# A change to a kernel

A Trainium2 kernel in raw Bass. Each change is traced through the code before it is run; then its result is given, and at the end why.

## The inputs

From the reference program:

~~~python
D_MODEL = 1024
BATCH = 1
SEQ = 512
DEPTH = 1
CHUNK = 64
N_META = 16
Q_BLOCK = 128
EPS = 1e-6
GLA_HEADS = 4
GLA_DK = 64
GLA_DV = 128
GLA_GATE_RANK = 16
GLA_TAU = 16.0
GLA_QK = GLA_HEADS * GLA_DK
GLA_VW = GLA_HEADS * GLA_DV
MLA_HEADS = 4
MLA_Q_RANK = 256
MLA_KV_RANK = 128
MLA_NOPE = 128
MLA_ROPE = 64
MLA_V = 128
MLA_OUT = MLA_HEADS * MLA_V
ROPE_BASE = 10000.0
D_MIX = GLA_VW + MLA_OUT
IN_WIDTHS = (GLA_QK, GLA_QK, GLA_VW, GLA_VW, GLA_GATE_RANK, MLA_Q_RANK, MLA_KV_RANK, MLA_ROPE)
D_IN = sum(IN_WIDTHS)
N_GROUPS = 8
EXPERTS_PER_GROUP = 8
N_EXPERTS = N_GROUPS * EXPERTS_PER_GROUP
TOP_K = 2
D_EXPERT = 512
MOE_BLOCK = 128
HG_HEADS = 8
HG_DK = 64
HG_DV = 64
HG_WIDTH = HG_HEADS * HG_DK
CONV_WIDTH = 512
CONV_K = 3
N_BRANCH = 2
PEER_HEADS = 8
PEER_NKEYS = 128
PEER_N = PEER_NKEYS * PEER_NKEYS
PEER_QDIM = 256
PEER_HALF = PEER_QDIM // 2
PEER_TOPK = 16
PEER_BLOCK = 128
IN_SPLITS = [HG_WIDTH] * 4 + [CONV_WIDTH] * 3 + [N_BRANCH * D_MODEL]
def setup_inputs(seed=0):
    out = dict(first_inputs(seed))
    for name, value in second_inputs(seed + 1).items():
        if name != "x":
            out[name + "_2"] = value
    return out
def setup_inputs(seed=0):
    import zlib
    import numpy as np
    out = dict(_drawn_inputs(seed))
    spreads = {}
    factors = {'mla_q_norm': 4.65,
     'mla_kv_norm': 3.791,
     'router_group_b': 11.61,
     'router_expert_b': 12.656,
     'hg_lb_logits_2': 4.142,
     'hg_out_norm_g_2': 12.171,
     'norm_final_g_2': 23.859,
     'gla_b_a': 3.236,
     'gla_out_norm': 6.238,
     'ffn_norm': 3.574,
     'norm_ffn_g_2': 10.805}
    for name, (base, spread) in spreads.items():
        noise = np.random.default_rng([zlib.crc32(name.encode()), seed]).standard_normal(out[name].shape)
        drawn = base * np.exp(spread * noise) if base else spread * noise
        out[name] = __import__('jax').numpy.asarray(drawn.astype(out[name].dtype))
    for name, factor in factors.items():
        out[name] = (out[name] * factor).astype(out[name].dtype)
    return out
~~~

## The kernel

This version passes the check below. Parts that the changes do not touch are left out, as marked.

~~~python
from contextlib import ExitStack
import numpy as np
import concourse.bass as bass
from concourse import mybir
F32 = mybir.dt.float32
U32 = mybir.dt.uint32
I32 = mybir.dt.int32
ACT = mybir.ActivationFunctionType
ALU = mybir.AluOpType
AX = mybir.AxisListType
P = 128
D = 1024
KD = D // P
SEQ = 512
META = 16
L = META + SEQ
NT = SEQ // P
EPS = 1e-6
CHUNK = 64
MAIN = slice(META, L)
PIECES = (slice(0, META), MAIN)
GLA_H, GLA_DK, GLA_DV, GLA_TAU, GATE_RANK = 4, 64, 128, 16.0, 16
MLA_H, NOPE, ROPE, MLA_V = 4, 128, 64, 128
N_GROUPS, PER_GROUP, D_EXPERT = 8, 8, 512
N_EXPERTS = N_GROUPS * PER_GROUP
KE = D_EXPERT // P
SLOTS = 64
SPILL = (2 * SEQ - 1) // SLOTS
MOE_BLOCKS = N_EXPERTS + SPILL + 1
HG_H, HG_D = 8, 64
# ... lines 31 to 37 stand in the diff
    at = 0
    for name, width in names:
        VEC[name] = slice(at, at + width)
        at += width
    return at
VEC_W = _vec([("mix", KD), ("ffn", KD), ("final", KD), ("mix2", KD), ("ffn2", KD), ("final2", KD),
              ("qn", 2), ("kvn", 1), ("gla_out", GLA_H), ("b_a", 2), ("hg_out", KH),
              ("lb0", KH), ("lb1", KH), ("conv", 3 * KH)])
class Chain:
    def __init__(self, engine, sem):
        self.engine, self.sem, self.n = engine, sem, 0
    def __call__(self, instruction):
        self.n += 1
        instruction.then_inc(self.sem, 1)
        self.engine.wait_ge(self.sem, self.n)
class Core:
    def __init__(self, nc, stack):
        self.nc, self.stack = nc, stack
        self.psum = stack.enter_context(nc.psum_tensor("psum", [P, 8, 512], F32))
        self.sems = []
    def sem(self, name):
        self.sems.append(self.nc.alloc_semaphore(name=name))
        return self.sems[-1]
    def lasting(self, name):
# ... lines 62 to 66 left out
    def sb(self, name, shape, dt=F32):
        return self.stack.enter_context(self.nc.sbuf_tensor("sb_" + name, shape, dt))
    def stage(self, name):
        return Stage(self, name)
class Stage:
    def __init__(self, core, name):
        self.core, self.name = core, name
# ... lines 74 to 78 left out
    def sb(self, name, shape, dt=F32):
        return self.stack.enter_context(self.core.nc.sbuf_tensor(f"{self.name}_{name}", shape, dt))
    def sem(self, name):
        return self.core.sem(f"{self.name}_{name}")
def norm(core, name, src, dst, gain, dim, pieces=(slice(0, SEQ),)):
    nc, ps = core.nc, core.psum
    nk = src.shape[1]
    width = src.shape[2]
    with core.stage(name) as st:
        sq = st.sb("sq", [P, nk, width])
        mean = st.sb("mean", [P, width])
        inv = st.sb("inv", [P, width])
        rs = st.sb("rs", [P, width])
        sq_ready, ss_ready = st.sem("sq"), st.sem("ss")
        inv_ready, rs_ready, own = st.sem("inv"), st.sem("rs"), st.sem("own")
        with nc.Block() as block:
            @block.scalar
            def _(act):
                for k in range(nk):
                    act.activation(sq[:, k], src[:, k], ACT.Square).then_inc(sq_ready, 1)
# ... lines 99 to 109 left out
            def _(dve):
# ... lines 111 to 115 left out
                dve.reciprocal(inv[:], mean[:]).then_inc(inv_ready, 1)
# ... lines 117 to 120 left out
U = 4
class Weights:
    def __init__(self, core):
        self.tiles = core.sb("tiles", [P, U, KD, P])
        self.rows = core.sb("rows", [P, KD, 512])
        self.ready = [core.lasting(f"tiles{u}") for u in range(U)]
        self.summed = [core.lasting(f"summed{u}") for u in range(U)]
        self.rows_ready, self.rows_free = core.lasting("rows"), core.lasting("rows_free")
        self.turns, self.loads = 0, 0
def first_tiles(core, sp, w):
    nk = w.shape[2]
    for u in range(U):
        if core.w.turns:
            sp.wait_ge(core.w.summed[u], core.w.turns)
        sp.dma_start(core.w.tiles[:, u, 0:nk], w[u]).then_inc(core.w.ready[u], 16)
def rows_ahead(core, sp, w):
    if core.w.loads:
        sp.wait_ge(core.w.rows_free, core.w.loads)
    sp.dma_start(core.w.rows[:], w).then_inc(core.w.rows_ready, 16)
    core.w.loads += 1
def project(core, name, w, rhs, n_tiles, pieces, finish, on_vector=False, following=None):
    nc, ps = core.nc, core.psum
    nk = rhs.shape[1]
    turns, done = n_tiles // U, core.w.turns
    wb, w_ready, summed = core.w.tiles, core.w.ready, core.w.summed
    assert n_tiles % U == 0
    core.w.turns += turns
    with core.stage(name) as st:
        out_free = [st.sem(f"free{u}") for u in range(U)]
        with nc.Block() as block:
            @block.sync
            def _(sp):
                with sp.Fori(0, turns - 1) as t:
                    for u in range(U):
                        sp.wait_ge(summed[u], t + (done + 1))
                        sp.dma_start(wb[:, u, 0:nk], w[t * U + (U + u)]).then_inc(w_ready[u], 16)
                if following is not None:
                    first_tiles(core, sp, following)
            @block.tensor
            def _(pe):
                with pe.Fori(0, turns) as t:
                    for u in range(U):
                        pe.wait_ge(w_ready[u], 16 * t + (16 * done + 16))
                        pe.wait_ge(out_free[u], t)
                        for b, c in enumerate(pieces):
                            for k in range(nk):
                                last = nc.tensor.matmul(ps[:, u + 4 * b, 0:c.stop - c.start], wb[:, u, k],
                                                        rhs[:, k, c], start=k == 0, stop=k == nk - 1)
                        last.then_inc(summed[u], 1)
            def empty(engine):
                with engine.Fori(0, turns) as t:
                    for u in range(U):
                        engine.wait_ge(summed[u], t + (done + 1))
                        for b, c in enumerate(pieces):
                            last = finish(engine, t * U + u, ps[:, u + 4 * b, 0:c.stop - c.start], c)
                        last.then_inc(out_free[u], 1)
            if on_vector:
                @block.vector
                def _(dve):
                    empty(dve)
            else:
                @block.scalar
                def _(act):
                    empty(act)
def setup(core, A):
    nc = core.nc
    core.h = core.sb("h", [P, KD, L])
    core.ones = core.sb("ones", [P, P])
    core.ident = core.sb("ident", [P, P])
    core.vec = core.sb("vec", [P, VEC_W])
    loaded = core.sem("setup_loaded")
    with nc.Block() as block:
        @block.sync
        def _(sp):
            sp.dma_start(core.h[:], A["xT"]).then_inc(loaded, 16)
            first_tiles(core, sp, A["w_in"])
            sp.dma_start(core.vec[:], A["vectors"]).then_inc(loaded, 16)
            sp.dma_start(core.ident[:], A["ident"]).then_inc(loaded, 16)
            rows_ahead(core, sp, A["w_v"])
            sp.wait_ge(loaded, 48)
# ... lines 201 to 203 left out
def by_token(core, name, w, xn, out, tiles, extra=None, ahead=None):
    nc, ps = core.nc, core.psum
    nk, width = w.shape[1], w.shape[2]
    wb, loads = core.w.rows, core.w.loads
    with core.stage(name) as st:
        extra_ready, summed = st.sem("w"), st.sem("sum")
# ... lines 210 to 212 left out
        with nc.Block() as block:
# ... lines 214 to 220 left out
            def _(pe):
                pe.wait_ge(core.w.rows_ready, 16 * loads)
                for i, c0, n in tiles:
# ... lines 224 to 226 left out
                    last.then_inc(summed, 1)
                if extra:
# ... lines 229 to 233 left out
                    last.then_inc(summed, 1)
            @block.scalar
            def _(act):
                for j, (i, c0, n) in enumerate(tiles):
                    act.wait_ge(summed, j + 1)
                    last = act.activation(out[0:n, i], ps[0:n, i, 0:width], ACT.Copy)
                last.then_inc(core.w.rows_free, 1)
                if extra:
                    act.wait_ge(summed, len(tiles) + 1)
                    for b, c in enumerate(extra[2]):
                        act.activation(extra[1][:, c], ps[0:m, 6 + b, 0:c.stop - c.start], ACT.Copy)
def gla(core, A, zT, v, a_low, y, consts, loaded, ahead):
    nc, ps, vec, ident = core.nc, core.psum, core.vec, core.ident
    PAIRS, NC = 2, SEQ // CHUNK
    with core.stage("gla") as st:
# ... lines 249 to 255 left out
        gate_ps, lsig, decay = st.sem("gate"), st.sem("lsig"), st.sem("decay")
        acts, dves, logit_ready = st.sem("acts"), st.sem("dves"), st.sem("logit")
        b_ready, e_ready, k_ready = st.sem("b"), st.sem("e"), st.sem("k")
        kt_ps, kt_ready, u_ps, state_ready = st.sem("ktps"), st.sem("kt"), st.sem("u"), st.sem("state")
        s_ps, s_ready, o_ps = st.sem("sps"), st.sem("s"), st.sem("o")
        sq_ready, ss_ps, rs_ready, inv_ready, silu_ready = (
            st.sem(n) for n in ("sq", "ss", "rs", "inv", "silu"))
# ... lines 263 to 265 left out
        with nc.Block() as block:
# ... lines 267 to 270 left out
            def _(pe):
                pe.wait_ge(loaded, 48)
# ... lines 273 to 285 left out
                for p in range(PAIRS):
                    if p:
                        pe.wait_ge(state_ready, p)
                    for j in range(NC):
                        if j == 0:
                            rows, tile = slice(0, META), NT
                        else:
                            rows, tile = slice(CHUNK * ((j - 1) % 2), CHUNK * ((j - 1) % 2) + CHUNK), (j - 1) // 2
# ... lines 294 to 297 left out
                for i in range(NT):
# ... lines 299 to 305 left out
                    last.then_inc(s_ps, 1)
# ... lines 307 to 323 left out
            def _(act):
# ... lines 325 to 332 left out
                act.activation(ed[:], t1[:], ACT.Exp, scale=1.0 / GLA_TAU).then_inc(e_ready, 1)
                act.activation(zT[:, 4:8], zT[:, 4:8], ACT.Silu).then_inc(silu_ready, 1)
                act.wait_ge(k_ready, 1)
                for h in range(GLA_H):
                    act.wait_ge(o_ps, h + 1)
                    act.activation(t1[:, h // 2, 0:SEQ] if h % 2 == 0 else t2[:, h // 2, 0:SEQ],
                                   ps[:, h], ACT.Square).then_inc(sq_ready, 1)
# ... lines 340 to 345 left out
            def _(dve):
                step = Chain(dve, dves)
                dve.wait_ge(gate_ps, 1)
                for p in range(PAIRS):
                    for j, c in enumerate(PIECES):
                        dve.tensor_scalar(kd[:, p, c], ps[:, 2 * p + j, 0:c.stop - c.start],
                                          vec[:, VEC["b_a"]][:, p:p + 1], None, ALU.add).then_inc(logit_ready, 1)
# ... lines 353 to 366 left out
                dve.sem_inc(b_ready, 1)
# ... lines 368 to 372 left out
                dve.sem_inc(k_ready, 1)
# ... lines 374 to 377 left out
                dve.sem_inc(kt_ready, 1)
                for p in range(PAIRS):
                    dve.wait_ge(u_ps, p + 1)
                    step(dve.tensor_copy(state[:, p, 0], update_at(0)))
                    for j in range(1, NC):
                        end = META + j * CHUNK - 1
# ... lines 384 to 394 left out
                for h in range(GLA_H):
                    mean = (b if h % 2 == 0 else ls)[:, h // 2, 0:SEQ]
# ... lines 397 to 407 left out
def mla(core, A, zT, y, consts, loaded):
    nc, ps, vec, ident = core.nc, core.psum, core.vec, core.ident
    SCALE = float(NOPE + ROPE) ** -0.5
    with core.stage("mla") as st:
# ... lines 412 to 420 left out
        q_ps, q_out, k_ps, k_out, v_ps, v_out = (st.sem(n) for n in ("qp", "qo", "kp", "ko", "vp", "vo"))
        r_ps, dves = st.sem("rp"), st.sem("dv")
# ... lines 423 to 480 left out
        stat = st.sb("stat", [P, 4, 16])
        s_ps, s_free, mx, ex, pn, t_ps, t_out, o_ps, o_out, dves2 = (
# ... lines 483 to 487 left out
        with nc.Block() as block:
            @block.tensor
            def _(pe):
                def scores(b):
                    h, i = work[b]
                    if b >= 2:
                        pe.wait_ge(ex, b - 1)
                    r = slice(64 * (h % 2), 64 * (h % 2) + 64)
                    qc = slice(P * i, P * (i + 1))
                    n = P * (i + 1)
                    base = scores_at(b)
                    for o, c in ((base, slice(0, META)), (base + META, slice(META, META + n))):
                        out = flat[:, o:o + c.stop - c.start]
                        nc.tensor.matmul(out, q[:, h, qc], kn[:, h, c], start=True, stop=False)
                        last = nc.tensor.matmul(out, q[r, 4 + h // 2, qc], kr[r, c], start=False, stop=True)
                    last.then_inc(s_ps, 1)
# ... lines 504 to 538 left out
            def _(act):
                def exponentials(b):
                    h, i = work[b]
                    n = META + P * (i + 1)
                    act.wait_ge(mx, b + 1)
                    if b >= 2:
                        act.wait_ge(t_ps, b - 1)
                    act.activation(prob[:, b % 2, 0:n], flat[:, scores_at(b):scores_at(b) + n], ACT.Exp,
                                   bias=stat[:, 1, b:b + 1], scale=SCALE,
                                   accum_out=stat[:, 2, b:b + 1]).then_inc(ex, 1)
# ... lines 549 to 587 left out
def add_projection(core, name, w, y, following=None):
# ... lines 589 to 591 left out
def route(core, A, t, T_rows, slot_tok, slots_u, gates, block_tok, spill):
    nc, ps, ident = core.nc, core.psum, core.ident
    NB = MOE_BLOCKS
    NS = SPILL + 1
    NR = N_GROUPS + N_EXPERTS
    with core.stage("route") as st:
# ... lines 598 to 600 left out
        rows = st.sb("rows", [P, NT, D])
        lg = st.sb("lg", [P, NT, NR])
        g8, gi = st.sb("g8", [P, NT, 8]), st.sb("gi", [P, NT, 8], U32)
        e8, ei = st.sb("e8", [P, NT, 8]), st.sb("ei", [P, NT, 8], U32)
# ... lines 605 to 608 left out
        ea, eo, er = st.sb("ea", [P, NT]), st.sb("eo", [P, NT]), st.sb("er", [P, NT])
        xf = st.sb("xf", [P, 2, NT])
        pick = st.sb("pick", [P, 2, NT, N_EXPERTS])
        both = st.sb("both", [P, NT, N_EXPERTS])
# ... lines 613 to 615 left out
        le, ex = st.sb("le", [P, NS, N_EXPERTS]), st.sb("ex", [P, NS + 1])
        loaded, log_ps, row_ps, row_free, row_out, saved = (st.sem(n) for n in ("ld", "lg", "rp", "rf", "ro", "sv"))
        own, a_in, a_out, pick_ready, rank_ps, slot_ready, zeroed = (
            st.sem(n) for n in ("own", "ai", "ao", "pk", "rk", "sr", "zd"))
# ... lines 620 to 748 left out
def experts(core, A, T_rows, Y_rows, block_tok, spill):
    nc, ps, ident = core.nc, core.psum, core.ident
    F, RING, PAIRS = D_EXPERT, 8, N_EXPERTS // 2
# ... lines 752 to 756 left out
    with core.stage("moe") as st:
        wr = st.sb("w", [P, RING, KD * F])
        idx = st.sb("idx", [S2, 1], U32)
# ... lines 760 to 765 left out
        landed = [st.sem(f"w{n}") for n in range(RING)]
        gathered = [st.sem(f"xg{u}") for u in range(2)]
        stored = [st.sem(f"ys{u}") for u in range(2)]
        used = [st.sem(n) for n in ("gate", "up", "down")]
# ... lines 770 to 891 left out
        with nc.Block() as block:
            @block.sync
            def _(sp):
                def body(b):
                    for half in range(2):
                        e = sp.value_load(spill[0:1, slice_of(b * 2 + half)], min_val=0, max_val=N_EXPERTS - 1)
                        for kind in range(3):
                            sp.wait_ge(used[kind], b + PAIRS)
                            sp.dma_start(wr[:, 2 * kind + half], source[kind][e]).then_inc(landed[2 * kind + half], 16)
                spilled(sp, body)
            @block.gpsimd
            def _(pool):
                def body(b):
                    pool.wait_ge(turned, b + PAIRS)
                    pool.tensor_copy(idx[:], block_tok[:, slice_of(b + PAIRS)]).then_inc(idx_ready, 1)
                    pool.wait_ge(idx_ready, b + 1)
                    pool.sem_inc(gate_pool, 1)
# ... lines 909 to 932 left out
            def _(act):
                def body(b):
# ... lines 935 to 937 left out
                    act.sem_inc(gate_act, 1)
# ... lines 939 to 941 left out
def combine(core, A, Y_flat, slots_u, gates):
    nc, ps, ident = core.nc, core.psum, core.ident
    with core.stage("comb") as st:
        g = st.sb("g", [P, 2, NT, D])
        own = st.sem("own")
        got = [st.sem(f"got{n}") for n in range(2 * NT)]
        mixed, t_ps, t_out = st.sem("mixed"), st.sem("tps"), st.sem("tout")
        with nc.Block() as block:
# ... lines 950 to 962 left out
            def _(dve):
                step = Chain(dve, own)
                for i in range(NT):
# ... lines 966 to 968 left out
                    dve.scalar_tensor_tensor(out=g[:, 0, i], in0=g[:, 0, i], scalar=gates[:, 0, i:i + 1],
                                             in1=g[:, 1, i], op0=ALU.mult, op1=ALU.add).then_inc(mixed, 1)
                for k in range(KD):
                    dve.wait_ge(t_ps, k + 1)
                    dve.tensor_tensor(core.h[:, k, MAIN], core.h[:, k, MAIN], ps[:, k], ALU.add).then_inc(t_out, 1)
            @block.tensor
            def _(pe):
                pe.wait_ge(mixed, NT)
# ... lines 977 to 994 left out
def hgrn(core, A, z, v, y):
    nc, ps, vec, ident = core.nc, core.psum, core.vec, core.ident
    NC = SEQ // CHUNK
    NL = len(LEVELS) + 1
    with core.stage("hg") as st:
# ... lines 1000 to 1005 left out
        F = st.sb("F", [P, 2, KH, SEQ])
        Q, K = st.sb("Q", [P, 2, KH, SEQ]), st.sb("K", [P, 2, KH, SEQ])
# ... lines 1008 to 1012 left out
        (loaded, acts, dves, pools, lb_in, lb_out, sig, forget, logf, b_ready, e_ready, k_ready, q_ready, kt_ps,
         kt_out, u_ps, state_ready, cleared, d_ready, f_ready, ql, kl, s_ps, s_out, o_ps, sq_ready, ss_ps, inv_ready,
         rs_ready, silu_g) = (st.sem(n) for n in (
             "ld", "act", "dve", "pool", "lbi", "lbo", "sig", "fg", "lf", "b", "e", "k", "q", "ktp", "kto", "u",
             "st", "cl", "d", "f", "ql", "kl", "sp", "so", "o", "sq", "ss", "inv", "rs", "sg"))
        with nc.Block() as block:
            @block.sync
            def _(sp):
                for dst, src in ((reset, "reset_main"), (mask[:], "level_masks"), (heads[:], "head_pairs")):
                    sp.dma_start(dst, A[src]).then_inc(loaded, 16)
# ... lines 1023 to 1025 left out
            def _(pool):
# ... lines 1027 to 1032 left out
                pool.sem_inc(cleared, 1)
                for n in range(NL - 1):
                    pool.wait_ge(f_ready, n + 1)
                    if n >= 2:
                        pool.wait_ge(s_ps, NT * (n - 1))
                    pool.tensor_tensor(K[:, n % 2], k, F[:, n % 2], ALU.mult).then_inc(kl, 1)
            @block.scalar
            def _(act):
# ... lines 1041 to 1044 left out
                act.sem_inc(q_ready, 1)
# ... lines 1046 to 1055 left out
                for p in range(KH):
                    act.wait_ge(o_ps, p + 1)
                    act.activation(Q[:, 0, p], ps[:, p], ACT.Square).then_inc(sq_ready, 1)
# ... lines 1059 to 1062 left out
            def _(dve):
# ... lines 1064 to 1068 left out
                dve.sem_inc(lb_in, 1)
# ... lines 1070 to 1077 left out
                dve.sem_inc(forget, 1)
# ... lines 1079 to 1081 left out
                dve.wait_ge(loaded, 48)
# ... lines 1083 to 1089 left out
                dve.sem_inc(b_ready, 1)
                def exponents(n):
# ... lines 1092 to 1099 left out
                    dve.sem_inc(d_ready, 1)
                def queries(n):
                    dve.wait_ge(f_ready, n + 1)
                    if n >= 2:
                        dve.wait_ge(s_ps, NT * (n - 1))
                    step(dve.tensor_tensor(Q[:, n % 2], q, F[:, n % 2], ALU.mult))
                    dve.sem_inc(ql, 1)
# ... lines 1107 to 1111 left out
                dve.sem_inc(k_ready, 1)
# ... lines 1113 to 1128 left out
                dve.sem_inc(state_ready, 1)
                for n in range(NL):
# ... lines 1131 to 1135 left out
                    for i in range(NT):
                        s = n * NT + i
                        dve.wait_ge(s_ps, s + 1)
                        for half in range(2):
                            dve.copy_predicated(att[:, i, half],
                                                mask[:, n:n + 1].to_broadcast([P, KH, P]),
                                                ps[:, 2 * (s % 4) + half].rearrange("p (h c) -> p h c", c=P)
                                                ).then_inc(s_out, 1)
# ... lines 1144 to 1154 left out
            def _(pe):
                pe.wait_ge(loaded, 48)
# ... lines 1157 to 1169 left out
                for n in range(NL):
# ... lines 1171 to 1173 left out
                    for i in range(NT):
                        s = n * NT + i
                        if s >= 4:
                            pe.wait_ge(s_out, 2 * (s - 3))
# ... lines 1178 to 1184 left out
                        last.then_inc(s_ps, 1)
                pe.wait_ge(s_out, 2 * NL * NT)
# ... lines 1187 to 1199 left out
def convolve(core, z, y):
    nc, w = core.nc, core.vec[:, VEC["conv"]]
    with core.stage("conv") as st:
        own = st.sem("own")
        with nc.Block() as block:
# ... lines 1205 to 1208 left out
            def _(dve):
# ... lines 1210 to 1212 left out
                for p in range(KH):
                    step(dve.tensor_scalar(y[:, p], u[:, p], w[:, 2 * KH + p:2 * KH + p + 1], None, ALU.mult))
                    for back in (1, 2):
                        tap = (2 - back) * KH + p
                        step(dve.scalar_tensor_tensor(out=y[:, p, back:], in0=u[:, p, 0:SEQ - back],
                                                      scalar=w[:, tap:tap + 1], in1=y[:, p, back:],
                                                      op0=ALU.mult, op1=ALU.add))
                step(dve.tensor_tensor(y[:], y[:], z[:, 0:KH], ALU.mult))
def second_mixer(core, A):
    with core.stage("mix2") as st:
        xn = st.sb("xn", [P, KD, SEQ])
        ya = st.sb("ya", [P, KH, SEQ])
        seq = (slice(0, SEQ),)
        norm(core, "n3", core.h[:, :, MAIN], core.h[:, :, MAIN], core.vec[:, VEC["final"]], D)
        norm(core, "n4", core.h[:, :, MAIN], xn, core.vec[:, VEC["mix2"]], D)
        with core.stage("mix2a") as s2:
            z, v = s2.sb("z", [P, 3 * KH, SEQ]), s2.sb("v", [P, NT, HG_W])
            project(core, "in2a", A["w_in2a"], xn, 3 * KH, seq,
                    lambda act, m, acc, c: act.activation(z[:, m], acc, ACT.Copy))
            by_token(core, "in2v", A["w_v2"], xn, v, [(i, P * i, P) for i in range(NT)])
            hgrn(core, A, z, v, ya)
        with core.stage("mix2b") as s2:
            z = s2.sb("z", [P, 28, SEQ])
            yb = s2.sb("yb", [P, KH, SEQ])
            project(core, "in2b", A["w_in2b"], xn, 28, seq,
                    lambda act, m, acc, c: act.activation(z[:, m], acc, ACT.Copy), following=A["w_bra"])
            convolve(core, z, yb)
            ga, gb = z[:, 12:20], z[:, 20:28]
            project(core, "bra", A["w_bra"], ya, KD, seq,
                    lambda dve, m, acc, c: dve.tensor_tensor(ga[:, m], ga[:, m], acc, ALU.mult), on_vector=True,
                    following=A["w_brb"])
            project(core, "brb", A["w_brb"], yb, KD, seq,
                    lambda dve, m, acc, c: dve.tensor_tensor(gb[:, m], gb[:, m], acc, ALU.mult), on_vector=True,
                    following=A["w_out2"])
            with core.nc.Block() as block:
                @block.vector
# ... lines 1249 to 1266 stand in the diff
        top, pos = st.sb("top", [P, K]), st.sb("pos", [P, K], U32)
# ... lines 1268 to 1296 stand in the diff
                sp.wait_ge(saved, 16 * NT)
# ... lines 1298 to 1397 stand in the diff
                    step(dve.match_replace(out=spare, in_to_replace=values[:, 0:8], in_values=src, imm_value=LOW))
# ... lines 1399 to 1409 stand in the diff
                    best(top[:], pos[:], cand[:], cand2[:])
                    step(dve.tensor_tensor(ex[:, g % 2], top[:], top[:, 0:1].to_broadcast([P, K]), ALU.subtract))
                    dve.sem_inc(e_in, 1)
                    step(dve.tensor_copy(idf[:], idx[:]))
                    step(dve.tensor_scalar(part[:, 0], pos[:], 4, None, ALU.logical_shift_right))
                    step(dve.tensor_scalar(part[:, 1], pos[:], K - 1, None, ALU.bitwise_and))
                    step(dve.tensor_copy(pf[:], part[:]))
                    for s in range(2):
                        step(dve.tensor_tensor(hit[:], pf[:, s].unsqueeze(2).to_broadcast([P, K, K]),
                                               io[:].unsqueeze(1).to_broadcast([P, K, K]), ALU.is_equal))
                        step(dve.tensor_tensor(hit[:], hit[:], idf[:, s].unsqueeze(1).to_broadcast([P, K, K]), ALU.mult))
                        step(dve.tensor_reduce(found[:, s], hit[:], AX.X, ALU.add))
                    step(dve.scalar_tensor_tensor(out=which[:], in0=found[:, 0], scalar=float(NKEYS), in1=found[:, 1],
                                                  op0=ALU.mult, op1=ALU.add))
                    dve.tensor_copy(pick[:, i, h * K:(h + 1) * K], which[:]).then_inc(picked, 1)
                    dve.wait_ge(e_out, g + 1)
# ... lines 1426 to 1441 stand in the diff
                    step(dve.tensor_scalar(stat[:, i, 1:2], stat[:, i, 0:1], 1.0 / D, EPS, ALU.mult, ALU.add))
                    step(dve.reciprocal(stat[:, i, 2:3], stat[:, i, 1:2]))
# ... lines 1444 to 1477 stand in the diff
        core.w = Weights(core)
        setup(core, A)
        first_mixer(core, A)
        first_ffn(core, A)
        core.recycle()
        second_mixer(core, A)
        core.recycle()
        second_ffn(core, A, out)
def _tiles(w):
    k, m = w.shape
    return w.reshape(k // P, P, m // P, P).transpose(2, 1, 0, 3)
def _rows(w):
    return w.reshape(w.shape[0] // P, P, w.shape[1]).transpose(1, 0, 2)
def _cols(g):
    return g.reshape(-1, P).T
def constants():
    c = {}
    s, t = np.arange(P)[:, None], np.arange(P)[None, :]
    c["ident"] = np.eye(P, dtype=np.float32)
    c["chunk_causal"] = ((s <= t) & (s // CHUNK == t // CHUNK)).astype(np.float32)
    starts = np.ones(L, np.float32)
    starts[0] = 0
    starts[META::CHUNK] = 0
    c["reset"] = np.broadcast_to(starts, (P, L))
# ... lines 1502 to 1521 left out
def lay_out(i):
# ... lines 1523 to 1550 left out
    a["w_query"] = _tiles(i["peer_w_query_2"][0])
    keys = np.stack([i["peer_keys1_2"][0], i["peer_keys2_2"][0]], axis=1)
# ... lines 1553 to 1577 left out
~~~

## The check

Each version is built for the chip and then run in the instruction-level simulator with its race detector on. The run must end, and the outputs must be finite and agree with the reference within bounds. A version can fail by a data race, a semaphore race, a deadlock, NaN or inf, wrong values, a read of memory that it has not written, or a refusal by the build. The simulator fills memory that was never written with NaN and refuses most reads of bytes that still belong to an earlier tile. The race detector takes semaphore waits and drains, with what follows from them, as order. Queue order serves between TensorE's matmuls and transposes, except in the row-tile case below; on another engine it does not order a compute instruction's write after an earlier compute instruction's read, whatever the distance. It also counts as data races, when nothing orders them, two engines on one PSUM bank and 32-partition quadrant, reads included; two matmuls from different row tiles of one tiling mode into one bank and quadrant; and two Pool instructions in which different Q7 cores both read or both write the same 16 partitions, the cores being counted from each operand's start partition. A wait on an engine's compute instruction covers its earlier compute instructions. Most reads of SBUF or PSUM bytes last written under another tensor's name are refused, padding included.

## Change 1, to the kernel above

~~~diff
--- before.py
+++ after.py
@@ -31,7 +31,7 @@
 HG_W = HG_H * HG_D
 KH = HG_W // P
 PEER_H, NKEYS, TOPK = 8, 128, 16
-RING = 14
+RING = 11
 LEVELS = (32, 16, 8, 4, 2, 1)
 VEC = {}
 def _vec(names):
@@ -1249,18 +1249,20 @@
                 def _(dve):
                     dve.tensor_tensor(ga, ga, gb, ALU.add)
             add_projection(core, "out2", A["w_out2"], ga, A["w_query"])
-def peer(core, A, ring, q, hn, out):
+def peer(core, A, hn, out):
     nc, ps, ident = core.nc, core.psum, core.ident
-    HS, H, K = 2 * PEER_H, PEER_H, TOPK
+    H, K = PEER_H, TOPK
     LOW = -3.0e38
-    HEADS, SLOTS_N, BATCH = NT * PEER_H, RING, 4
-    PICKS = H * K
+    PICKS, BATCH, GROUPS, KEPT = H * K, 2, 2 * NT * PEER_H // 2, 4
+    BATCHES, PER = NT * PICKS // BATCH, K // BATCH
+    DIAGS = 4
     with core.stage("peer") as st:
-        keys = ring[:, 7].rearrange("p (n c) -> p n c", c=NKEYS)
+        ring = st.sb("ring", [P, RING, 2 * D])
+        keys = st.sb("keys", [P, 2 * H, NKEYS])
+        q = st.sb("q", [P, 2, SEQ])
+        near, far = st.sb("near", [P, KEPT, 2, 2 * NKEYS]), st.sb("far", [P, H, 2, 2 * NKEYS])
         io = st.sb("iota", [P, K])
-        gain = core.w.tiles[:, 0].rearrange("p k c -> p (k c)")
-        hr = core.w.rows[:].rearrange("p (i b) c -> p i (b c)", b=2)
-        sc, sc2 = st.sb("sc", [P, NT, HS, NKEYS]), st.sb("sc2", [P, 2, NKEYS])
+        sc2 = st.sb("sc2", [P, 2, NKEYS])
         val, idx = st.sb("val", [P, 2, K]), st.sb("idx", [P, 2, K], U32)
         idf = st.sb("idf", [P, 2, K])
         cand, cand2 = st.sb("cand", [P, K * K]), st.sb("cand2", [P, K * K])
@@ -1268,29 +1270,38 @@
         part, pf = st.sb("part", [P, 2, K], U32), st.sb("pf", [P, 2, K])
         hit, found = st.sb("hit", [P, K, K]), st.sb("found", [P, 2, K])
         which = st.sb("which", [P, K])
-        ex, sums = st.sb("ex", [P, 2, K]), st.sb("sums", [P, HEADS, 2])
+        ex, sums = st.sb("ex", [P, 2, K]), st.sb("sums", [P, GROUPS, 2])
         pick = st.sb("pick", [P, NT, PICKS], U32)
-        gate, dots = (st.sb(n, [P, NT, PICKS]) for n in ("gate", "dots"))
-        acts = core.w.tiles[:, 3, 0:NT]
-        mix = core.w.tiles[:, 3, NT:2 * NT]
-        diag = core.w.tiles[:, 1].rearrange("p (u x) c -> p u x c", x=BATCH)
+        gate, dots = st.sb("gate", [P, NT, PICKS]), st.sb("dots", [P, NT, PICKS])
+        acts, mix = st.sb("acts", [P, DIAGS, BATCH]), st.sb("mix", [P, DIAGS, BATCH])
+        diag = st.sb("diag", [P, DIAGS, BATCH, P])
         stat = st.sb("stat", [P, NT, 4])
-        res = core.w.tiles[:, 2].rearrange("p k c -> p (k c)")
-        (loaded, own, s_ps, s_out, r_ps, r_out, picked, e_in, e_out, dotted, gelued, mixed, diagonal, spent, summed, squared,
-         meaned, rooted, done) = (
-            st.sem(n) for n in ("ld", "own", "sp", "so", "rp", "ro", "pick", "ei", "eo", "dot", "gelu", "mix", "diag",
-                                "spent", "sum", "sq", "mean", "root", "done"))
-        landed = [st.sem(f"row{n}") for n in range(SLOTS_N)]
-        saved = st.sem("saved")
-        BATCHES = NT * PICKS // BATCH
+        hr = core.w.rows[:].rearrange("p (i b) c -> p i (b c)", b=2)
+        gain = core.w.tiles[:, 0].rearrange("p k c -> p (k c)")
+        res = core.w.tiles[:, 1].rearrange("p k c -> p (k c)")
+        (loaded, own, q_ps, q_out, s_ps, s_out, r_ps, r_out, picked, e_in, e_out, dotted, gelued, mixed, diagonal, spent,
+         squared, meaned, rooted, done, saved, gain_in) = (
+            st.sem(n) for n in ("ld", "own", "qp", "qo", "sp", "so", "rp", "ro", "pick", "ei", "eo", "dot", "gelu", "mix",
+                                "diag", "spent", "sq", "mean", "root", "done", "saved", "gain"))
+        landed = [st.sem(f"row{n}") for n in range(RING)]
+        w_ready, w_used, turns = core.w.ready, core.w.summed, core.w.turns
+        def tile_of(g):
+            return 2 * (g // (2 * H)) + g % 2
+        def head_of(g):
+            return g % (2 * H) // 2
         def place(b):
-            return b * BATCH // PICKS, b * BATCH % PICKS
+            g = b // PER
+            return tile_of(g), head_of(g) * K + b % PER * BATCH
         with nc.Block() as block:
             @block.sync
             def _(sp):
-                sp.dma_start(keys, A["keys"]).then_inc(loaded, 16)
+                sp.dma_start(keys[:], A["keys"]).then_inc(loaded, 16)
                 sp.dma_start(io[:], A["iota16"]).then_inc(loaded, 16)
-                sp.dma_start(gain, A["final2_rows"]).then_inc(loaded, 16)
+                for m in range(U, 2 * H):
+                    sp.wait_ge(w_used[m % U], turns + m // U)
+                    sp.dma_start(core.w.tiles[:, m % U], A["w_query"][m]).then_inc(w_ready[m % U], 16)
+                sp.wait_ge(w_used[0], turns + 2 * H // U)
+                sp.dma_start(gain, A["final2_rows"]).then_inc(gain_in, 16)
                 for i in range(NT):
                     sp.wait_ge(done, i + 1)
                     sp.dma_start(out[i], res).then_inc(saved, 16)
@@ -1298,100 +1309,161 @@
             @block.gpsimd
             def _(pool):
                 for n in range(NT * PICKS):
-                    i, j, slot = n // PICKS, n % PICKS, n % SLOTS_N
+                    g, slot = n // K, n % RING
+                    i, j = tile_of(g), head_of(g) * K + n % K
                     if n % K == 0:
-                        pool.wait_ge(picked, n // K + 1)
-                    if n == 0:
-                        pool.wait_ge(s_ps, NT)
-                        pool.wait_ge(r_ps, NT)
-                    if n >= SLOTS_N:
-                        pool.wait_ge(spent, n - SLOTS_N + 1)
+                        pool.wait_ge(picked, g + 1)
+                    if n >= RING:
+                        pool.wait_ge(spent, n - RING + 1)
                     pool.indirect_dma_start(out=ring[:, slot], out_offset=None, in_=A["peer_uv"],
                                             in_offset=bass.IndirectOffsetOnAxis(ap=pick[:, i, j:j + 1], axis=0)
                                             ).then_inc(landed[slot], 16)
             @block.tensor
             def _(pe):
-                pe.wait_ge(loaded, 48)
-                for i in range(NT):
-                    if i >= 1:
-                        pe.wait_ge(s_out, i)
-                    for n in range(HS):
-                        last = nc.tensor.matmul(ps[:, n // 4, (n % 4) * P:(n % 4 + 1) * P], q[:, n, i * P:(i + 1) * P],
-                                                keys[:, n], start=True, stop=True)
+                def query(h, s):
+                    m = 2 * h + s
+                    pe.wait_ge(w_ready[m % U], 16 * (turns + m // U + 1))
+                    if h >= 1:
+                        pe.wait_ge(q_out, 2 * (h - 1) + s + 1)
+                    for k in range(KD):
+                        last = nc.tensor.matmul(ps[:, 4 + s], core.w.tiles[:, m % U, k], hn[:, k], start=k == 0, stop=k == KD - 1)
+                    last.then_inc(w_used[m % U], 1)
+                    pe.sem_inc(q_ps, 1)
+                def scores(h):
+                    if h == 0:
+                        pe.wait_ge(loaded, 32)
+                    pe.wait_ge(q_out, 2 * h + 2)
+                    if h >= 1:
+                        pe.wait_ge(s_out, 2 * h)
+                    for s in range(2):
+                        for i in range(NT):
+                            last = nc.tensor.matmul(ps[:, 6 + s, i * P:(i + 1) * P], q[:, s, i * P:(i + 1) * P],
+                                                    keys[:, 2 * h + s], start=True, stop=True)
                     last.then_inc(s_ps, 1)
-                    if i >= 2:
-                        pe.wait_ge(r_out, 2 * i - 2)
+                def rows(i, bank):
                     for k in range(KD):
-                        last = nc.tensor.transpose(ps[:, 4 + 2 * (i % 2) + k // 4, (k % 4) * P:(k % 4 + 1) * P],
+                        last = nc.tensor.transpose(ps[:, bank + k // 4, (k % 4) * P:(k % 4 + 1) * P],
                                                    hn[:, k, i * P:(i + 1) * P], ident[:])
                     last.then_inc(r_ps, 1)
-                pe.wait_ge(s_out, NT)
-                pe.wait_ge(r_out, 2 * NT)
+                def residual(i):
+                    for k in range(KD):
+                        nc.tensor.matmul(ps[:, 2 * i + k // 4, (k % 4) * P:(k % 4 + 1) * P],
+                                         core.h[:, k, META + i * P:META + (i + 1) * P], ident[:],
+                                         start=k % 4 == 0, stop=False, skip_group_check=True)
+                query(0, 0)
+                query(0, 1)
+                rows(0, 0)
+                scores(0)
+                rows(1, 2)
+                query(1, 0)
+                query(1, 1)
+                pe.wait_ge(r_out, 4)
+                residual(0)
+                residual(1)
+                scores(1)
+                query(2, 0)
+                query(2, 1)
+                scores(2)
                 for b in range(BATCHES):
-                    i, j0 = place(b)
-                    bank = 2 * (i % 2)
-                    if j0 == 0:
-                        if i >= 2:
-                            pe.wait_ge(done, i - 1)
-                        for k in range(KD):
-                            nc.tensor.matmul(ps[:, bank + k // 4, (k % 4) * P:(k % 4 + 1) * P],
-                                             core.h[:, k, META + i * P:META + (i + 1) * P], ident[:],
-                                             start=k % 4 == 0, stop=False, skip_group_check=True)
+                    i, j = place(b)
+                    g, at = b // PER, b % PER
+                    if g < 10 and at == 0:
+                        query(3 + g // 2, g % 2)
+                    if g < 10 and g % 2 == 1 and at == PER // 2:
+                        scores(3 + g // 2)
+                    if g == 11 and at == 0:
+                        pe.wait_ge(q_out, 2 * H)
+                        rows(2, 4)
+                    if g == 12 and at == 0:
+                        pe.wait_ge(s_out, 2 * H)
+                        rows(3, 6)
+                    if g in (14, 15) and at == 0:
+                        pe.wait_ge(r_out, 2 * NT)
+                        residual(g - 12)
                     pe.wait_ge(diagonal, BATCH * (b + 1))
                     for x in range(BATCH):
-                        slot = (b * BATCH + x) % SLOTS_N
-                        end = j0 + x == PICKS - 1
+                        slot = (b * BATCH + x) % RING
+                        end = j + x == PICKS - 1
                         for c in range(2):
-                            last = nc.tensor.matmul(ps[:, bank + c], diag[:, b % 2, x], ring[:, slot, D + 512 * c:D + 512 * (c + 1)],
+                            last = nc.tensor.matmul(ps[:, 2 * i + c], diag[:, b % DIAGS, x], ring[:, slot, D + 512 * c:D + 512 * (c + 1)],
                                                     start=False, stop=end, skip_group_check=True)
                         last.then_inc(spent, 1)
             @block.scalar
             def _(act):
-                for i in range(NT):
-                    act.wait_ge(s_ps, i + 1)
-                    act.activation(sc[:, i], ps[:, 0:4].rearrange("p b (n c) -> p (b n) c", c=P), ACT.Copy).then_inc(s_out, 1)
+                def query_out(h, s):
+                    act.wait_ge(q_ps, 2 * h + s + 1)
+                    if h >= 1:
+                        act.wait_ge(s_ps, h)
+                    act.activation(q[:, s], ps[:, 4 + s], ACT.Copy).then_inc(q_out, 1)
+                def scores_out(h):
+                    act.wait_ge(s_ps, h + 1)
+                    if h >= KEPT:
+                        act.wait_ge(picked, 2 * (h - KEPT) + 2)
+                    act.activation(near[:, h % KEPT], ps[:, 6:8, 0:2 * P], ACT.Copy).then_inc(s_out, 1)
+                    act.activation(far[:, h], ps[:, 6:8, 2 * P:4 * P], ACT.Copy).then_inc(s_out, 1)
+                def rows_out(i, bank):
                     act.wait_ge(r_ps, i + 1)
                     for c in range(2):
-                        act.activation(hr[:, i, 512 * c:512 * (c + 1)], ps[:, 4 + 2 * (i % 2) + c], ACT.Copy).then_inc(r_out, 1)
+                        act.activation(hr[:, i, 512 * c:512 * (c + 1)], ps[:, bank + c], ACT.Copy).then_inc(r_out, 1)
                 def exponentials(g):
                     act.wait_ge(e_in, g + 1)
                     act.activation(ex[:, g % 2], ex[:, g % 2], ACT.Exp, accum_out=sums[:, g, 0:1]).then_inc(e_out, 1)
                 def gelu(b):
                     i, j = place(b)
                     act.wait_ge(dotted, BATCH * (b + 1))
-                    act.activation(acts[:, i, j:j + BATCH], dots[:, i, j:j + BATCH], ACT.Gelu).then_inc(gelued, 1)
+                    if b >= DIAGS:
+                        act.wait_ge(mixed, b - DIAGS + 1)
+                    act.activation(acts[:, b % DIAGS], dots[:, i, j:j + BATCH], ACT.Gelu).then_inc(gelued, 1)
                 def diagonals(b):
-                    i, j = place(b)
                     act.wait_ge(mixed, b + 1)
-                    if b >= 2:
-                        act.wait_ge(spent, BATCH * (b - 1))
+                    if b >= DIAGS:
+                        act.wait_ge(spent, BATCH * (b - DIAGS + 1))
                     for x in range(BATCH):
-                        act.activation(diag[:, b % 2, x], ident[:], ACT.Copy, scale=mix[:, i, j + x:j + x + 1]).then_inc(diagonal, 1)
+                        act.activation(diag[:, b % DIAGS, x], ident[:], ACT.Copy, scale=mix[:, b % DIAGS, x:x + 1]).then_inc(diagonal, 1)
                 def squares(i):
-                    act.wait_ge(spent, PICKS * (i + 1))
+                    act.wait_ge(spent, PICKS * (2 * (i // 2) + 2) - (K if i % 2 == 0 else 0))
+                    if i == 0:
+                        act.wait_ge(gain_in, 16)
                     if i >= 1:
                         act.wait_ge(saved, 16 * i)
                     act.activation(res.rearrange("p (b c) -> p b c", b=2),
-                                   ps[:, 2 * (i % 2):2 * (i % 2) + 2], ACT.Square, accum_out=stat[:, i, 0:1]).then_inc(squared, 1)
+                                   ps[:, 2 * i:2 * i + 2], ACT.Square, accum_out=stat[:, i, 0:1]).then_inc(squared, 1)
                     act.wait_ge(meaned, i + 1)
                     act.activation(stat[:, i, 3:4], stat[:, i, 2:3], ACT.Sqrt).then_inc(rooted, 1)
-                per = K // BATCH
-                for g in range(3):
-                    exponentials(g)
+                query_out(0, 0)
+                query_out(0, 1)
+                scores_out(0)
+                rows_out(0, 0)
+                rows_out(1, 2)
+                exponentials(0)
+                query_out(1, 0)
+                query_out(1, 1)
+                exponentials(1)
+                scores_out(1)
+                query_out(2, 0)
+                query_out(2, 1)
+                scores_out(2)
                 for b in range(BATCHES):
+                    g, at = b // PER, b % PER
                     gelu(b)
                     if b >= 1:
                         diagonals(b - 1)
-                    if b % per == per - 1 and b // per + 3 < HEADS:
-                        exponentials(b // per + 3)
-                    if b * BATCH % PICKS == BATCH and b > BATCH:
-                        squares(b * BATCH // PICKS - 1)
+                    if g < 10 and at == 1:
+                        query_out(3 + g // 2, g % 2)
+                    if g < 10 and g % 2 == 1 and at == PER - 2:
+                        scores_out(3 + g // 2)
+                    if g in (11, 12) and at == 1:
+                        rows_out(g - 9, 4 if g == 11 else 6)
+                    if at == PER // 2 and g + 2 < GROUPS:
+                        exponentials(g + 2)
+                    if g in (15, 16, 31) and at == 2:
+                        squares({15: 0, 16: 1, 31: 2}[g])
                 diagonals(BATCHES - 1)
                 squares(NT - 1)
             @block.vector
             def _(dve):
                 step = Chain(dve, own)
-                dve.wait_ge(loaded, 48)
+                dve.wait_ge(loaded, 32)
                 def best(values, places, src, spare):
                     step(dve.max(values[:, 0:8], src))
                     dve.max_index(places[:, 0:8], values[:, 0:8], src)
@@ -1399,11 +1471,11 @@
                     step(dve.max(values[:, 8:16], spare))
                     step(dve.max_index(places[:, 8:16], values[:, 8:16], spare))
                 def retrieve(g):
-                    i, h = g // H, g % H
-                    if h == 0:
-                        dve.wait_ge(s_out, i + 1)
+                    i, h = tile_of(g), head_of(g)
+                    dve.wait_ge(s_out, 2 * h + 2 if i >= 2 else 2 * h + 1)
+                    kept = near[:, h % KEPT] if i < 2 else far[:, h]
                     for s in range(2):
-                        best(val[:, s], idx[:, s], sc[:, i, 2 * h + s], sc2[:, s])
+                        best(val[:, s], idx[:, s], kept[:, s, (i % 2) * P:(i % 2 + 1) * P], sc2[:, s])
                     step(dve.tensor_tensor(cand[:].rearrange("p (a b) -> p a b", b=K),
                                            val[:, 0].unsqueeze(2).to_broadcast([P, K, K]),
                                            val[:, 1].unsqueeze(1).to_broadcast([P, K, K]), ALU.add))
@@ -1426,16 +1498,20 @@
                     step(dve.reciprocal(sums[:, g, 1:2], sums[:, g, 0:1]))
                     step(dve.tensor_scalar(gate[:, i, h * K:(h + 1) * K], ex[:, g % 2], sums[:, g, 1:2], None, ALU.mult))
                 def products(b):
-                    i, j0 = place(b)
+                    i, j = place(b)
+                    if b % PER == 0:
+                        dve.wait_ge(r_out, 2 * i + 2)
                     for x in range(BATCH):
                         n = b * BATCH + x
-                        dve.wait_ge(landed[n % SLOTS_N], 16 * (n // SLOTS_N + 1))
-                        dve.tensor_tensor_reduce(ring[:, n % SLOTS_N, 0:D], ring[:, n % SLOTS_N, 0:D], hr[:, i], 1.0, 0.0, ALU.mult, ALU.add,
-                                                 dots[:, i, j0 + x:j0 + x + 1]).then_inc(dotted, 1)
+                        dve.wait_ge(landed[n % RING], 16 * (n // RING + 1))
+                        dve.tensor_tensor_reduce(ring[:, n % RING, 0:D], ring[:, n % RING, 0:D], hr[:, i], 1.0, 0.0, ALU.mult, ALU.add,
+                                                 dots[:, i, j + x:j + x + 1]).then_inc(dotted, 1)
                 def mixing(b):
                     i, j = place(b)
                     dve.wait_ge(gelued, b + 1)
-                    dve.tensor_tensor(mix[:, i, j:j + BATCH], acts[:, i, j:j + BATCH], gate[:, i, j:j + BATCH],
+                    if b >= DIAGS:
+                        dve.wait_ge(diagonal, BATCH * (b - DIAGS + 1))
+                    dve.tensor_tensor(mix[:, b % DIAGS], acts[:, b % DIAGS], gate[:, i, j:j + BATCH],
                                       ALU.mult).then_inc(mixed, 1)
                 def finish(i):
                     dve.wait_ge(squared, i + 1)
@@ -1444,34 +1520,29 @@
                     dve.sem_inc(meaned, 1)
                     dve.wait_ge(rooted, i + 1)
                     for c in range(2):
-                        last = dve.scalar_tensor_tensor(out=res[:, 512 * c:512 * (c + 1)], in0=ps[:, 2 * (i % 2) + c],
+                        last = dve.scalar_tensor_tensor(out=res[:, 512 * c:512 * (c + 1)], in0=ps[:, 2 * i + c],
                                                         scalar=stat[:, i, 3:4], in1=gain[:, 512 * c:512 * (c + 1)],
                                                         op0=ALU.mult, op1=ALU.mult)
                     step(last)
                     dve.sem_inc(done, 1)
-                per = K // BATCH
-                for g in range(3):
-                    retrieve(g)
-                dve.wait_ge(r_out, 2 * NT)
+                retrieve(0)
+                retrieve(1)
                 for b in range(BATCHES):
+                    g, at = b // PER, b % PER
                     products(b)
                     if b >= 1:
                         mixing(b - 1)
-                    if b % per == per - 1 and b // per + 3 < HEADS:
-                        retrieve(b // per + 3)
-                    if b * BATCH % PICKS == 2 * BATCH and b > 2 * BATCH:
-                        finish(b * BATCH // PICKS - 1)
+                    if at == PER // 2 and g + 2 < GROUPS:
+                        retrieve(g + 2)
+                    if g in (15, 16, 31) and at == 4:
+                        finish({15: 0, 16: 1, 31: 2}[g])
                 mixing(BATCHES - 1)
                 finish(NT - 1)
 def second_ffn(core, A, out):
     with core.stage("ffn2") as st:
-        ring = st.sb("ring", [P, RING, 2 * D])
-        q = ring[:, 8:12].rearrange("p s (a c) -> p (s a) c", c=SEQ)
-        hn = ring[:, 12:14].rearrange("p s (a c) -> p (s a) c", c=SEQ)
+        hn = st.sb("hn", [P, KD, SEQ])
         norm(core, "n5", core.h[:, :, MAIN], hn, core.vec[:, VEC["ffn2"]], D)
-        project(core, "query", A["w_query"], hn, 2 * PEER_H, (slice(0, SEQ),),
-                lambda act, m, acc, c: act.activation(q[:, bass.ds(m, 1)].rearrange("p o c -> p (o c)"), acc, ACT.Copy))
-        peer(core, A, ring, q, hn, out)
+        peer(core, A, hn, out)
 def program(nc, A, out):
     with ExitStack() as stack:
         core = Core(nc, stack)
~~~

### Trace

1. Hunks in order.
 - `RING` 14 to 11.
 - `peer` signature; constants `BATCH` 2, `GROUPS` 32, `KEPT` 4, `BATCHES` 256, `PER` 8, `DIAGS` 4. Own buffers `ring`, `keys`, `q`, `near`, `far`; `sc` removed.
 - `acts`, `mix`, `diag` become four-deep rings; `gain` is `tiles[:, 0]`, `res` is `tiles[:, 1]`; new semaphores `q_ps`, `q_out`, `gain_in`; `tile_of`, `head_of`, `place`.
 - Sync streams `w_query` tiles 4..15, then `gain`.
 - Pool: group order changes, waits on `s_ps`/`r_ps` removed.
 - PE: query, scores, transposes and residual interleaved with row matmuls, tile i in banks 2i, 2i+1.
 - ScalarE: matching evacuations, `gelu`, `diagonals`, `squares` at new places.
 - VectorE: `retrieve`, `products`, `mixing`, `finish` at new places.
 - `second_ffn`: `hn` allocated, query projection removed.

2. Space. Removed: ring 114688 + `sc` 32768 = 147456 bytes per partition. Added: ring 90112, keys 8192, q 4096, near 8192, far 16384, hn 16384, diag 4096, acts and mix 64: 147520. Growth is 64 bytes. Persistent tensors printed: 16896 + 512 + 512 + 324 + 16384 + 16384 = 51012. Small peer tensors: 11712. Total 210244, against about 208 KiB in the Trainium skill's SBUF page. It fits as far as the printed tensors go.

3. Weight stream. Is each tile loaded before use and free before reload? `add_projection(..., A["w_query"])` passes it on as the following weights. Tile m=0 waits for 16*(turns+1). For m=4 Sync waits `w_used[0]` >= turns+1, which query(0,0) gives. For m=15 it waits `w_used[3]` >= turns+3, given by m=3, 7, 11. `gain` waits for turns+4, reached after m=12. This closes on `sp.wait_ge(w_used[0], turns + 2 * H // U)`.

4. Query evacuation. `last.then_inc(w_used[m % U], 1)` is followed by a bare `pe.sem_inc(q_ps, 1)`, and ScalarE reads `ps[:, 4 + s]` after `q_ps` alone. Is the matmul covered? The PSUM page of the Trainium skill says that an increment on a trailing sequencer instruction is not a completion signal. The check says that a wait on an engine's compute instruction covers its earlier compute instructions, and may count this increment as one. The printed lines do not settle how this increment is issued. It stays a possible data race.

5. Preamble. PE: query(0,*), rows(0), scores(0), rows(1), query(1,*), `r_out` >= 4, residuals, scores(1), query(2,*), scores(2). scores(0) needs `q_out` 2, from the first two evacuations. query(1,0) needs `q_out` 1. scores(1) needs `q_out` 4 and `s_out` 2. ScalarE's exponentials(0) and (1) need retrieve(0) and (1), both reading head 0, so `s_out` 1 suffices. query_out(2,0) needs `s_ps` 2. No cycle arises here.

6. Score buffers. Does `near[:, h % 4]` get overwritten early? scores_out(4) waits `picked` >= 2, after groups 0 and 1 consumed head 0. The last, scores_out(7) at g=9, waits `picked` >= 8; retrieve(7) runs during g=5. retrieve(2h) runs in g=2h-2, while scores_out(h) for h >= 3 is issued in g=2h-5. Both directions close.

7. Banks. rows(2,4) follows `q_out` 16, rows(3,6) follows `s_out` 16, residual(2) and residual(3) follow `r_out` 8. residual(2) starts banks 4 and 5 at k=0 and k=4, clearing their written-bits, and the later blocks overwrite cleared columns. Tile 0 ends with g=14: `spent` = 240, which equals `PICKS*2 - K`. Banks close.

8. Rings. Row n waits `spent` >= n-10; diag slot b waits `spent` >= 2(b-3); acts waits `mixed` >= b-3; mix waits `diagonal` >= 2(b-3). At b=4 these are 2, 1 and 2, each reached by batch 0. They close.

9. Final normalisation, first trip. ScalarE at g=15, at=2 has b = 122. Its order is gelu(122), diagonals(121), squares(0). After gelu(122), `gelued` = 123. squares(0) waits `spent` 240 (met: batch 119 needs only diagonals(119)) and `gain_in`, increments `squared`, and then stops at `act.wait_ge(meaned, i + 1)` until `meaned` = 1.
 `meaned` is incremented only in `finish(0)`, which VectorE issues at g=15, at=4, that is b = 124. Before it, in program order:
 - b=123: products(123), mixing(122), needing `gelued` >= 123: met.
 - b=124: products(124), mixing(123), whose `dve.wait_ge(gelued, b + 1)` needs `gelued` >= 124.
 The 124th increment comes from gelu(123), which sits behind squares(0) on ScalarE. So ScalarE waits for `meaned` and VectorE waits for `gelued`.

10. Is there another source for either count? `gelued` is incremented only in `gelu`, `meaned` only in `finish`. A second loop exists as well: at b=124 VectorE runs retrieve(17) before finish(0), and its `dve.wait_ge(e_out, g + 1)` needs exponentials(17). ScalarE issues that at at=4 of g=15, again after squares(0).
 The old placement resolves the comparison. There squares(0) stood at b=33 and finish(0) at b=34, where mixing(33) needed `gelued` 34, already given by gelu(33). The gap was one batch; it is now two, and a retrieve falls inside it. The same cycle would recur at g=16 and g=31.

11. Weighing. The wait cycle at b = 122/124 holds on every schedule, since it rests on program order and counts alone. The `q_ps` increment is a possible race that would be met earlier, but the check's own coverage rule may order it. The forecast is a hang: ScalarE held in squares(0), VectorE held before finish(0), and the PE, Pool and Sync queues starving behind them.

Verdict before the run: it deadlocks (chance of passing: 3 in 100).

### Result

The version failed with a data race.

~~~text
PsumBankConflict: PSUM bank conflict (core 0): Activation READ(psum) and the earlier PE WRITE(psum) both use PSUM bank 4, partitions 0-31, and nothing orders them: the earlier instruction is PE instruction #3521 and engine Activation is only synchronized with PE instructions through #3513.
Prior Instruction I-10149 :  PE Matmult out=[dt.float32@psum_set+2048:[[4096, 128], [1, 512]]] in=[dt.float32@ffn2_hn_set+3584:[[4096, 128], [1, 512]], dt.float32@sb_tiles_set+896:[[4096, 128], [1, 128]]] start_tensor_calc=False stop_tensor_calc=True tile_size=(128, 128) tile_position=(0, 0)  update:S[lasting_summed0]++1
Current Instruction I-11747 : ACT Activation wait:S[peer_qp]>=1 out=[dt.float32@peer_q_set:[[1024, 128], [1, 512]]] in=[dt.float32@psum_set+2048:[[4096, 128], [1, 512]], 0, 1, 0] func=ActivationFunctionType.Copy  update:S[peer_qo]++1
~~~

## Trying a fix

Step 4 found this: `peer_qp` >= 1 covers PE only through #3513, while matmul #3521 updates only `lasting_summed0`. ScalarE must wait on `w_used[m % U]`, incremented by the matmul itself. The cycle of steps 9 and 10 remains behind it, so `finish` must precede `mixing(b + 1)` and the retrieve.

~~~diff
--- before.py
+++ after.py
@@ -1280,7 +1280,7 @@
         gain = core.w.tiles[:, 0].rearrange("p k c -> p (k c)")
         res = core.w.tiles[:, 1].rearrange("p k c -> p (k c)")
-        (loaded, own, q_ps, q_out, s_ps, s_out, r_ps, r_out, picked, e_in, e_out, dotted, gelued, mixed, diagonal, spent,
+        (loaded, own, q_out, s_ps, s_out, r_ps, r_out, picked, e_in, e_out, dotted, gelued, mixed, diagonal, spent,
          squared, meaned, rooted, done, saved, gain_in) = (
-            st.sem(n) for n in ("ld", "own", "qp", "qo", "sp", "so", "rp", "ro", "pick", "ei", "eo", "dot", "gelu", "mix",
+            st.sem(n) for n in ("ld", "own", "qo", "sp", "so", "rp", "ro", "pick", "ei", "eo", "dot", "gelu", "mix",
                                 "diag", "spent", "sq", "mean", "root", "done", "saved", "gain"))
         landed = [st.sem(f"row{n}") for n in range(RING)]
@@ -1329,5 +1329,4 @@
                         last = nc.tensor.matmul(ps[:, 4 + s], core.w.tiles[:, m % U, k], hn[:, k], start=k == 0, stop=k == KD - 1)
                     last.then_inc(w_used[m % U], 1)
-                    pe.sem_inc(q_ps, 1)
                 def scores(h):
                     if h == 0:
@@ -1392,5 +1391,6 @@
             def _(act):
                 def query_out(h, s):
-                    act.wait_ge(q_ps, 2 * h + s + 1)
+                    m = 2 * h + s
+                    act.wait_ge(w_used[m % U], turns + m // U + 1)
                     if h >= 1:
                         act.wait_ge(s_ps, h)
@@ -1535,5 +1535,5 @@
                     if at == PER // 2 and g + 2 < GROUPS:
                         retrieve(g + 2)
-                    if g in (15, 16, 31) and at == 4:
+                    if g in (15, 16, 31) and at == 3:
                         finish({15: 0, 16: 1, 31: 2}[g])
                 mixing(BATCHES - 1)
~~~

Query tile m gives increment turns + m // U + 1 on its last matmul, so ScalarE's read now follows the write; later increments follow in PE order. With `finish(0)` at b = 123, `mixing(122)` needs `gelued` 123, already given by gelu(122), and retrieve(17) comes afterwards. The same holds at b = 131 and 251. `products(123)` needs rows freed only by earlier diagonals. Left-out lines and an unseen data race remain the main risks. Chance of passing: 83 in 100.

The patched version passed the check.

The pass confirms the two corrections together, not each alone; in particular no run reached the wait cycle before it was moved. The patched version was not run on a chip. Both faults are cured: ScalarE waits on the increment that the query matmul already carried, and `finish` moves one batch earlier. No part of the change is given up, and `peer` prints no other bare increment on PE.

## Why change 1 failed

The deciding rule is in the PSUM page of the Trainium skill: an increment on a sequencer instruction waits only until earlier work is dispatched, so it can fire before that work completes. It must sit on the producing instruction, on a later compute instruction of that engine or on a drain, unless the engine has waited for that work's completion or drained before the increment. Before the change the query went through `project`, where `empty` waits on `summed[u]`, raised by the last matmul itself.

By the same page a chip could be harmed: the read may overlap the write, with a bank collision and wrong data (not run).

The trace in hindsight. Step 4 found the right pair and cited the right page, then left it open. It allowed that "A wait on an engine's compute instruction covers its earlier compute instructions" might extend to `pe.sem_inc(q_ps, 1)`, an increment attached to no matmul; the message shows that it does not. The printed VectorE code showed the contrast: `Chain` waits for the engine's own completion before `dve.sem_inc(meaned, 1)`, while `query` has no such wait. Step 11 then ranked this race below the hang, although `query_out(0, 0)` comes before any batch.

The cycle of steps 9 and 10 stands by the code, though no run reached it. In the patched version `finish(0)` comes after `mixing(122)` and before `retrieve(17)`, so everything that VectorE needs before it was issued on ScalarE before `squares(0)`.

To carry over. When a change adds a bare `sem_inc` on an engine after its work, check that the engine has waited for that work's completion or drained, or that the consumer waits on an increment attached to the last instruction of that work. Rank a race in the first trip above a hang many batches later.
